# Layer-0 start-up reordered: modulation weights prefetched through the attention pool's slots, norm statistics split from their reduction, projection groups interleaved

A Trainium2 kernel in Tile, reviewed for correctness before it was run.

## The reference

~~~python
import math
import jax, jax.numpy as jnp
from jax import lax
import numpy as np
D_MODEL = 1024
BATCH = 1
SEQ = 256
DEPTH = 2
CTX_LEN = 256
GRID_W = 64
FN_GROUPS = 4
FN_GROUP_DIM = 128
FN_WIDTH = FN_GROUPS * FN_GROUP_DIM
DA_HEADS = 4
DA_HEAD_DIM = 64
DA_V_DIM = 2 * DA_HEAD_DIM
DA_QK_WIDTH = DA_HEADS * 2 * DA_HEAD_DIM
DA_V_WIDTH = DA_HEADS * DA_V_DIM
DA_Q_BLOCK = 128
NA_HEADS = 8
NA_HEAD_DIM = 64
NA_WIDTH = NA_HEADS * NA_HEAD_DIM
NA_ROWS = 8
NA_COLS = 16
NA_Q_BLOCK_W = 16
NA_K_BLOCK_W = 32
ROPE_THETA = 10000.0
ROPE_AXIS_DIM = DA_HEAD_DIM // 2
N_BRANCH = 3
PROJ_SPLITS = (
    FN_WIDTH,
    FN_WIDTH + DA_QK_WIDTH,
    FN_WIDTH + 2 * DA_QK_WIDTH,
    FN_WIDTH + 2 * DA_QK_WIDTH + DA_V_WIDTH,
    FN_WIDTH + 2 * DA_QK_WIDTH + DA_V_WIDTH + NA_WIDTH,
    FN_WIDTH + 2 * DA_QK_WIDTH + DA_V_WIDTH + 2 * NA_WIDTH,
    FN_WIDTH + 2 * DA_QK_WIDTH + DA_V_WIDTH + 3 * NA_WIDTH,
)
PROJ_WIDTH = PROJ_SPLITS[-1] + N_BRANCH * D_MODEL
D_FF = 2816
CONV_W = 3
N_MOD = 6
NORM_EPS = 1e-6
SUBLN_EPS = 1e-5
NEG_INF = -1e30
kernel_name = "hybrid_fnet_diffattn_natten_dit_block"
def rms_norm(x, g, eps=NORM_EPS):
    xf = x.astype(jnp.float32)
    y = xf * lax.rsqrt(jnp.mean(xf * xf, axis=-1, keepdims=True) + eps)
    return (y * g.astype(jnp.float32)).astype(x.dtype)
def modulate(h, shift, scale):
    return h * (1.0 + scale) + shift
def axial_rope_tables(n_tokens):
    t = jnp.arange(n_tokens, dtype=jnp.int32)
    row = (t // GRID_W).astype(jnp.float32)
    col = (t % GRID_W).astype(jnp.float32)
    n_freq = ROPE_AXIS_DIM // 2
    inv = ROPE_THETA ** (-jnp.arange(n_freq, dtype=jnp.float32) / n_freq)
    ang = jnp.stack([row[:, None] * inv, col[:, None] * inv], axis=1)
    return jnp.cos(ang), jnp.sin(ang)
def apply_axial_rope(x, cos, sin):
    shp = x.shape
    xr = x.astype(jnp.float32).reshape(shp[:-1] + (2, 2, ROPE_AXIS_DIM // 2))
    a, b = xr[..., 0, :], xr[..., 1, :]
    cb = cos[None, :, None, None]
    sb = sin[None, :, None, None]
    out = jnp.stack([a * cb - b * sb, a * sb + b * cb], axis=-2)
    return out.reshape(shp).astype(x.dtype)
def dwconv3(x, w, b):
    xp = jnp.pad(x, ((0, 0), (1, 1), (0, 0)))
    return xp[:, :-2] * w[0] + xp[:, 1:-1] * w[1] + xp[:, 2:] * w[2] + b
def fourier_mix(u):
    bsz, n, _ = u.shape
    ug = u.astype(jnp.float32).reshape(bsz, n, FN_GROUPS, FN_GROUP_DIM)
    f = jnp.fft.fft2(ug, axes=(1, 3), norm="ortho").real
    return f.reshape(bsz, n, FN_WIDTH).astype(u.dtype)
def diff_attend(q, k, v, lam):
    s = jnp.einsum('bqhmd,bkhmd->bhmqk', q, k).astype(jnp.float32) * (DA_HEAD_DIM ** -0.5)
    p = jax.nn.softmax(s, axis=-1)
    w = p[:, :, 0] - lam * p[:, :, 1]
    return jnp.einsum('bhqk,bkhe->bqhe', w.astype(v.dtype), v)
def diff_attention_latent(q, k_all, v_all, lam):
    bsz, n, h, m, d = q.shape
    nb = n // DA_Q_BLOCK
    qb = q.reshape(bsz, nb, DA_Q_BLOCK, h, m, d).swapaxes(0, 1)
    out = lax.map(lambda qi: diff_attend(qi, k_all, v_all, lam), qb)
    return out.swapaxes(0, 1).reshape(bsz, n, h, DA_V_DIM)
def softmax_attend(q, k, v):
    s = jnp.einsum('bqhd,bkhd->bhqk', q, k).astype(jnp.float32) * (q.shape[-1] ** -0.5)
    p = jax.nn.softmax(s, axis=-1).astype(v.dtype)
    return jnp.einsum('bhqk,bkhe->bqhe', p, v)
def neighbourhood_attention_latent(q, k, v, k_ctx, v_ctx, rpb):
    bsz, n, h, d = q.shape
    rows = n // GRID_W
    kh = min(NA_ROWS, rows)
    ncb = GRID_W // NA_Q_BLOCK_W
    qg = (q * (d ** -0.5)).reshape(bsz, rows, ncb, NA_Q_BLOCK_W, h, d)
    kg = k.reshape(bsz, rows, GRID_W, h, d)
    vg = v.reshape(bsz, rows, GRID_W, h, d)
    qcol = np.arange(GRID_W).reshape(ncb, NA_Q_BLOCK_W)
    c0 = np.clip(qcol - NA_COLS // 2, 0, GRID_W - NA_COLS)
    kc0 = np.clip(np.arange(ncb) * NA_Q_BLOCK_W - NA_COLS // 2, 0, GRID_W - NA_K_BLOCK_W)
    kcol = kc0[:, None] + np.arange(NA_K_BLOCK_W)
    col_ok = (kcol[:, None, :] >= c0[:, :, None]) & (kcol[:, None, :] < c0[:, :, None] + NA_COLS)
    dc = np.clip(kcol[:, None, :] - qcol[:, :, None] + NA_COLS - 1, 0, 2 * NA_COLS - 2)
    bias_c = rpb.astype(jnp.float32)[:, :, dc]
    bias_c = jnp.where(jnp.asarray(col_ok)[None, None], bias_c, NEG_INF)
    bias_c = jnp.transpose(bias_c, (0, 2, 3, 1, 4))
    kcol_j = jnp.asarray(kcol, dtype=jnp.int32)
    n_lat = kh * NA_K_BLOCK_W
    def one_row(r):
        r0 = jnp.clip(r - kh // 2, 0, rows - kh)
        q_r = lax.dynamic_index_in_dim(qg, r, axis=1, keepdims=False)
        k_rows = lax.dynamic_slice_in_dim(kg, r0, kh, axis=1)
        v_rows = lax.dynamic_slice_in_dim(vg, r0, kh, axis=1)
        k_blk = k_rows[:, :, kcol_j]
        v_blk = v_rows[:, :, kcol_j]
        bias = lax.dynamic_slice_in_dim(bias_c, r0 - r + NA_ROWS - 1, kh, axis=3)
        s_lat = jnp.einsum('bjqhd,bkjwhd->bhjqkw', q_r, k_blk).astype(jnp.float32) + bias
        s_ctx = jnp.einsum('bjqhd,bchd->bhjqc', q_r, k_ctx).astype(jnp.float32)
        s = jnp.concatenate([s_lat.reshape(s_lat.shape[:4] + (n_lat,)), s_ctx], axis=-1)
        p = jax.nn.softmax(s, axis=-1).astype(v.dtype)
        p_lat = p[..., :n_lat].reshape(s_lat.shape)
        p_ctx = p[..., n_lat:]
        o = (jnp.einsum('bhjqkw,bkjwhe->bjqhe', p_lat, v_blk)
             + jnp.einsum('bhjqc,bche->bjqhe', p_ctx, v_ctx))
        return o.reshape(bsz, GRID_W, h * d)
    out = lax.map(one_row, jnp.arange(rows, dtype=jnp.int32))
    return out.swapaxes(0, 1).reshape(bsz, n, h * d)
def mixer(h_lat, h_ctx, w_in, b_gate, w_a, lam_vec, subln_g, w_b, rpb, w_c, w_out,
          lam_init, cos, sin, with_ctx_out):
    bsz = h_lat.shape[0]
    w_fa, w_bq, w_bk, w_bv, w_cq, w_ck, w_cv, w_g = jnp.split(w_in, PROJ_SPLITS, axis=1)
    lv = lam_vec.astype(jnp.float32)
    lam = jnp.exp(jnp.sum(lv[0] * lv[1])) - jnp.exp(jnp.sum(lv[2] * lv[3])) + lam_init
    def da_qk(h, w):
        return (h @ w).reshape(h.shape[0], h.shape[1], DA_HEADS, 2, DA_HEAD_DIM)
    def heads(h, w, nh, dh):
        return (h @ w).reshape(h.shape[0], h.shape[1], nh, dh)
    def diff_post(o):
        return (rms_norm(o, subln_g, SUBLN_EPS) * (1.0 - lam_init)).reshape(bsz, o.shape[1], DA_V_WIDTH)
    def merge(h, fa, db, nc):
        gates = jax.nn.sigmoid(h @ w_g + b_gate)
        g_a, g_b, g_c = jnp.split(gates, N_BRANCH, axis=-1)
        return (g_a * (fa @ w_a) + g_b * (db @ w_b) + g_c * (nc @ w_c)) @ w_out
    kb_c = da_qk(h_ctx, w_bk)
    vb_c = heads(h_ctx, w_bv, DA_HEADS, DA_V_DIM)
    kc_c = heads(h_ctx, w_ck, NA_HEADS, NA_HEAD_DIM)
    vc_c = heads(h_ctx, w_cv, NA_HEADS, NA_HEAD_DIM)
    fa = fourier_mix(h_lat @ w_fa)
    qb = apply_axial_rope(da_qk(h_lat, w_bq), cos, sin)
    kb = apply_axial_rope(da_qk(h_lat, w_bk), cos, sin)
    vb = heads(h_lat, w_bv, DA_HEADS, DA_V_DIM)
    db = diff_post(diff_attention_latent(qb, jnp.concatenate([kb, kb_c], axis=1),
                                         jnp.concatenate([vb, vb_c], axis=1), lam))
    nc = neighbourhood_attention_latent(heads(h_lat, w_cq, NA_HEADS, NA_HEAD_DIM),
                                        heads(h_lat, w_ck, NA_HEADS, NA_HEAD_DIM),
                                        heads(h_lat, w_cv, NA_HEADS, NA_HEAD_DIM),
                                        kc_c, vc_c, rpb)
    y_lat = merge(h_lat, fa, db, nc)
    if not with_ctx_out:
        return y_lat, None
    n_ctx = h_ctx.shape[1]
    fa_c = fourier_mix(h_ctx @ w_fa)
    db_c = diff_post(diff_attend(da_qk(h_ctx, w_bq), kb_c, vb_c, lam))
    nc_c = softmax_attend(heads(h_ctx, w_cq, NA_HEADS, NA_HEAD_DIM), kc_c, vc_c).reshape(bsz, n_ctx, NA_WIDTH)
    y_ctx = merge(h_ctx, fa_c, db_c, nc_c)
    return y_lat, y_ctx
def conv_ffn(h, w_up, conv_w, conv_b, w_down):
    u = dwconv3(h @ w_up, conv_w, conv_b)
    a, b = jnp.split(u, 2, axis=-1)
    return (jax.nn.silu(a) * b) @ w_down
def setup_inputs(seed: int = 0) -> dict:
    key = jax.random.key(seed)
    ks = jax.random.split(key, 24)
    f32 = jnp.float32
    def nrm(k, shape, s):
        return s * jax.random.normal(k, shape, f32)
    L, D = DEPTH, D_MODEL
    return {
        "x": nrm(ks[0], (BATCH, SEQ, D), 1.0),
        "c": nrm(ks[1], (BATCH, D), 1.0),
        "ctx": nrm(ks[2], (BATCH, CTX_LEN, D), 1.0),
        "c_ctx": nrm(ks[3], (D,), 1.0),
        "w_ada": nrm(ks[4], (L, D, N_MOD * D), 0.5 * D ** -0.5),
        "b_ada": nrm(ks[5], (L, N_MOD * D), 0.02),
        "g_mix": 1.0 + nrm(ks[6], (L, D), 0.02),
        "g_ffn": 1.0 + nrm(ks[7], (L, D), 0.02),
        "w_in": nrm(ks[8], (L, D, PROJ_WIDTH), D ** -0.5),
        "b_gate": nrm(ks[9], (L, N_BRANCH * D), 0.02),
        "w_a": nrm(ks[10], (L, FN_WIDTH, D), FN_WIDTH ** -0.5),
        "lam": nrm(ks[11], (L, 4, DA_HEAD_DIM), 0.1),
        "subln_g": 1.0 + nrm(ks[12], (L, DA_V_DIM), 0.02),
        "w_b": nrm(ks[13], (L, DA_V_WIDTH, D), DA_V_WIDTH ** -0.5),
        "rpb": nrm(ks[14], (L, NA_HEADS, 2 * NA_ROWS - 1, 2 * NA_COLS - 1), 0.1),
        "w_c": nrm(ks[15], (L, NA_WIDTH, D), NA_WIDTH ** -0.5),
        "w_out": nrm(ks[16], (L, D, D), D ** -0.5),
        "w_up": nrm(ks[17], (L, D, 2 * D_FF), D ** -0.5),
        "conv_w": nrm(ks[18], (L, CONV_W, 2 * D_FF), CONV_W ** -0.5),
        "conv_b": nrm(ks[19], (L, 2 * D_FF), 0.02),
        "w_down": nrm(ks[20], (L, D_FF, D), D_FF ** -0.5),
        "g_final": 1.0 + nrm(ks[21], (D,), 0.02),
    }
def reference(x, c, ctx, c_ctx, w_ada, b_ada, g_mix, g_ffn, w_in, b_gate, w_a, lam,
              subln_g, w_b, rpb, w_c, w_out, w_up, conv_w, conv_b, w_down, g_final):
    n_tok = x.shape[1]
    cos, sin = axial_rope_tables(n_tok)
    silu_c = jax.nn.silu(c)
    silu_cc = jax.nn.silu(c_ctx)
    h_x = x
    h_c = ctx
    for l in range(DEPTH):
        last = l == DEPTH - 1
        lam_init = 0.8 - 0.6 * math.exp(-0.3 * l)
        mod = (silu_c @ w_ada[l] + b_ada[l])[:, None, :]
        mod_c = silu_cc @ w_ada[l] + b_ada[l]
        sh1, sc1, gt1, sh2, sc2, gt2 = jnp.split(mod, N_MOD, axis=-1)
        csh1, csc1, cgt1, csh2, csc2, cgt2 = jnp.split(mod_c, N_MOD, axis=-1)
        a_x = modulate(rms_norm(h_x, g_mix[l]), sh1, sc1)
        a_c = modulate(rms_norm(h_c, g_mix[l]), csh1, csc1)
        y_x, y_c = mixer(a_x, a_c, w_in[l], b_gate[l], w_a[l], lam[l], subln_g[l], w_b[l],
                         rpb[l], w_c[l], w_out[l], lam_init, cos, sin, not last)
        h_x = h_x + gt1 * y_x
        f_x = modulate(rms_norm(h_x, g_ffn[l]), sh2, sc2)
        h_x = h_x + gt2 * conv_ffn(f_x, w_up[l], conv_w[l], conv_b[l], w_down[l])
        if not last:
            h_c = h_c + cgt1 * y_c
            f_c = modulate(rms_norm(h_c, g_ffn[l]), csh2, csc2)
            h_c = h_c + cgt2 * conv_ffn(f_c, w_up[l], conv_w[l], conv_b[l], w_down[l])
    return rms_norm(h_x, g_final)
_drawn_inputs = setup_inputs
def setup_inputs(seed=0):
    import zlib
    import numpy as np
    out = dict(_drawn_inputs(seed))
    spreads = {}
    factors = {'g_mix': 8.0,
     'g_ffn': 6.693,
     'b_gate': 8.0,
     'lam': 3.766,
     'subln_g': 8.0,
     'rpb': 8.0,
     'conv_b': 7.135,
     'g_final': 2.749}
    for name, (base, spread) in spreads.items():
        noise = np.random.default_rng([zlib.crc32(name.encode()), seed]).standard_normal(out[name].shape)
        drawn = base * np.exp(spread * noise) if base else spread * noise
        out[name] = __import__('jax').numpy.asarray(drawn.astype(out[name].dtype))
    for name, factor in factors.items():
        out[name] = (out[name] * factor).astype(out[name].dtype)
    return out
~~~

## The kernel before

This version passed the check below.

Parts that the change does not touch are left out, as marked.

~~~python
import math
from contextlib import ExitStack
import numpy as np
import concourse.bass as bass
import concourse.tile as tile
from concourse import mybir
from concourse._compat import with_exitstack
F32 = mybir.dt.float32
F32R = mybir.dt.float32r
AF = mybir.ActivationFunctionType
ALU = mybir.AluOpType
AX = mybir.AxisListType
PSUM = bass.MemoryType.PSUM
P = 128
D = 1024
KT = D // P
NL = 2
NTOK = 256
NFF = 22
EPS = 1e-6
SUB_EPS = 1e-5
DN = 4
WOFF = ((0, 0), (32, 48))
WHEN_D, WHEN_N = 1, 2
SWAP16 = [(i + 16) % 32 for i in range(32)]
SM = {}
# ... lines 27 to 31 left out
SMW = -(-_o // 64) * 64
CN = {}
_o = 0
for _n, _w in (("ident", 128), ("ones", 1), ("cos", 256), ("sin", 256), ("dft", 2 * 256), ("dftd", 256)):
    CN[_n] = (_o, _o + _w)
    _o += _w
CNW = -(-_o // 64) * 64
@with_exitstack
def trunk(ctx: ExitStack, tc: tile.TileContext, xT, small, const, lamr, crep, nab, wada, wadaT, wint, wink, winkw, wabc,
          wout, wup, wdn, out):
    nc = tc.nc
    pe, act, dve, pool = nc.tensor, nc.scalar, nc.vector, nc.gpsimd
    cp = ctx.enter_context(tc.tile_pool(name="cp", bufs=1))
    wp = ctx.enter_context(tc.tile_pool(name="wp", bufs=1))
    st = ctx.enter_context(tc.tile_pool(name="st", bufs=1))
    ps = ctx.enter_context(tc.tile_pool(name="ps", bufs=1, space=PSUM))
    NB = {"pp": 2, "sc": 3, "tr": 2, "o": 1}
    def bank(tag):
        return ps.tile([P, 512], F32, tag=tag, name=tag, bufs=NB[tag])
    cyc = ["pp", "sc", "tr", "pp", "sc", "tr", "sc"]
    state = {"wide": True, "i": 0, "lo": dve, "w": 2, "l": 0}
    def big():
        if not state["wide"]:
            return bank("pp")
        state["i"] += 1
        return bank(cyc[state["i"] % 7])
    def stat(n):
        return st.tile([P, 16], F32, tag="st", name="st", bufs=24)[:, :n]
    sm = cp.tile([P, SMW], F32, name="sm")
    cst = cp.tile([P, CNW], F32, name="cst")
    h = cp.tile([P, KT, 512], F32, name="h")
    aH = cp.tile([P, KT, 512], F32R, name="aH")
    aL = cp.tile([P, KT, 512], F32R, name="aL")
    mhalf = cp.tile([P, 64], F32, name="mhalf")
    ones = cp.tile([P, 64], F32, name="ones")
    crs = [cp.tile([P, D], F32, name=f"cr{s}") for s in range(2)]
    mods = [cp.tile([P, 48, 2], F32, name=f"mod{l}") for l in range(NL)]
    gains = [cp.tile([P, 16, 2], F32, name=f"gain{l}") for l in range(NL)]
    lams = [cp.tile([P, 64], F32, name=f"lam{l}") for l in range(NL)]
    def S(name, i=0, n=1):
        a = SM[name][0] + i
        return sm[:, a:a + n]
    def C(name):
        a, b = CN[name]
        return cst[:, a:b]
    ident = C("ident")
    LAT, CTX = slice(0, NTOK), slice(NTOK, 2 * NTOK)
    STR = (LAT, CTX)
    def raw_unit(src, n=1024):
        t = wp.tile([P, 1024], F32, tag="wr", name="wr", bufs=4)
        nc.sync.dma_start(t[:, :n], src)
        return t
    def unit(src, n=1024, off=None):
        t = raw_unit(src, n)
        i = state["w"] = (state["w"] + 1) % 3
        a, b = off or WOFF[state["l"]]
        hi = wp.tile([P, 1088], F32R, tag=f"wh{i}", name=f"w{'abc'[i]}h")[:, a:a + 1024]
        lo = wp.tile([P, 1088], F32R, tag=f"wl{i}", name=f"w{'abc'[i]}l")[:, b:b + 1024]
        act.copy(hi[:, :n], t[:, :n])
        state["lo"].tensor_tensor(out=lo[:, :n], in0=t[:, :n], in1=hi[:, :n].bitcast(F32), op=ALU.subtract)
        return hi, lo
    def ada_group(l, g, nst):
        c = slice(g * 8, g * 8 + 8)
        dve.tensor_tensor(out=mods[l][:, c, 0:nst], in0=mods[l][:, c, 0:nst],
                          in1=S("b_ada", l * 48 + g * 8, 8).unsqueeze(2).broadcast_to([P, 8, nst]), op=ALU.add)
        if g in (1, 4):
            ada_gain(l, g, 0, 8, nst)
    def ada_gain(l, g, h0, n, nst):
        d0 = (0 if g == 1 else 8) + h0
        dve.scalar_tensor_tensor(out=gains[l][:, d0:d0 + n, 0:nst], in0=mods[l][:, g * 8 + h0:g * 8 + h0 + n, 0:nst],
                                 scalar=1.0,
                                 in1=S("g_mix" if g == 1 else "g_ffn", l * 8 + h0, n).unsqueeze(2).broadcast_to(
                                     [P, n, nst]), op0=ALU.add, op1=ALU.mult)
    def ada_piece(q, csil, tmp):
        acc = bank("tr")
        for w in range(2):
            for u in range(2):
                t = raw_unit(wada[q, w, u])
                for j in range(4):
                    pe.matmul(acc[32 * j:32 * j + 32, w * 256:(w + 1) * 256], lhsT=csil[:, 4 * u + j, :],
                              rhs=t[:, j * 256:(j + 1) * 256], start=(u == 0), stop=(u == 1),
                              tile_position=(0, 32 * j), skip_group_check=True)
        part = tmp("o")
        act.copy(part, acc)
        fin = bank("tr")
        for b in range(4):
            pe.transpose(out=fin[:, b * P:(b + 1) * P], in_=part[:, b * P:(b + 1) * P], identity=ident)
        fv = fin.rearrange("p (b j s) -> p b s j", b=4, j=4)
        for w in range(2):
            m0 = 8 * w + 2 * q
            dve.reduce_sum(mods[0][:, m0:m0 + 2, :], fv[:, 2 * w:2 * w + 2, 0:2, :], axis=AX.X)
            dve.tensor_tensor(out=mods[0][:, m0:m0 + 2, :], in0=mods[0][:, m0:m0 + 2, :],
                              in1=S("b_ada", m0, 2).unsqueeze(2).broadcast_to([P, 2, 2]), op=ALU.add)
        ada_gain(0, 1, 2 * q, 2, 2)
    env = {}
    tasks, pend = [], []
    def ada_run():
        (l, g, m, nst), w = pend.pop(0)
        for s in range(nst):
            scr = env["scr"]() if s < nst - 1 else w
            dve.scalar_tensor_tensor(out=scr, in0=w, scalar=1.0, in1=crs[s],
                                     op0=ALU.mult, op1=ALU.mult, accum_out=mods[l][:, m, s:s + 1])
        if m % 8 == 7:
            ada_group(l, g, nst)
    def spare():
        if pend:
            ada_run()
        if tasks:
            t = tasks.pop(0)
            pend.append((t, env["raw"](wadaT[t[0], t[2]])))
    def flush():
        while pend:
            ada_run()
    def ada_plan(l, groups, nst):
        tasks.extend((l, g, m, nst) for g in groups for m in range(g * 8, g * 8 + 8))
    def stat_tile(ss, k, c, tmp, sqa, eng=pool, late=None):
        n = c.stop - c.start
        t0 = c.start // P
        if k == 0:
            act.activation(sqa[:, c], h[:, k, c], AF.Square)
            return
        sq = tmp("rt")[:, :n]
        act.activation(sq, h[:, k, c], AF.Square)
        if k < KT - 1:
            eng.tensor_tensor(out=sqa[:, c], in0=sqa[:, c], in1=sq, op=ALU.add)
            return
        if late is None:
            stat_sum(ss, c, sqa, sq)
        else:
            late.append(lambda: stat_sum(ss, c, sqa, sq))
    def stat_sum(ss, c, sqa, sq):
        n = c.stop - c.start
        t0 = c.start // P
        for x, o in ((sqa, c.start), (sq, 0)):
            for t in range(n // P):
                pe.matmul(ss[:, t0 + t:t0 + t + 1], lhsT=x[:, o + t * P:o + (t + 1) * P], rhs=ones[:, 0:1],
                          start=(x is sqa and t0 + t == 0), stop=(x is sq), skip_group_check=True)
    def rstd(ss, c):
        n = (c.stop - c.start) // P
        t0 = c.start // P
        ms = stat(n)
        dve.tensor_scalar(out=ms, in0=ss[:, t0:t0 + n], scalar1=1.0 / D, scalar2=EPS, op0=ALU.mult, op1=ALU.add)
        rs = stat(n)
        pool.tensor_tensor(out=rs, in0=ms, in1=mhalf[:, :n], op=ALU.pow)
        return rs
    def rstd_bank(ss, c, rb=None):
        n = (c.stop - c.start) // P
        rs = rstd(ss, c)
        rb = big() if rb is None else rb
        for t in range(n):
            pe.matmul(rb[:, t * P:(t + 1) * P], lhsT=rs[:, t:t + 1].broadcast_to([P, P]), rhs=ident,
                      start=True, stop=True)
        return rb
    def norm_tile(rb, off, l, which, k, s, tmp):
        c = STR[s]
        shift = mods[l][:, (0 if which == 0 else 24) + k, s:s + 1]
        t = tmp("rt")[:, :NTOK]
        dve.scalar_tensor_tensor(out=t, in0=h[:, k, c], scalar=gains[l][:, which * 8 + k, s:s + 1],
                                 in1=rb[:, off:off + NTOK], op0=ALU.mult, op1=ALU.mult)
        if k % 2:
            act.activation(t, t, AF.Identity, bias=shift)
            act.copy(aH[:, k, c], t)
            pool.tensor_tensor(out=aL[:, k, c], in0=t, in1=aH[:, k, c].bitcast(F32), op=ALU.subtract)
        else:
            act.activation(aH[:, k, c], t, AF.Identity, bias=shift)
            dve.scalar_tensor_tensor(out=aL[:, k, c], in0=t, scalar=shift, in1=aH[:, k, c].bitcast(F32),
                                     op0=ALU.add, op1=ALU.subtract)
    def norm_mod(ss, l, which, s, tmp):
        rb = rstd_bank(ss, STR[s])
        for k in range(KT):
            norm_tile(rb, 0, l, which, k, s, tmp)
    def residual(l, which, m, acc, s):
        c = STR[s]
        dve.scalar_tensor_tensor(out=h[:, m, c], in0=acc[:, c], scalar=mods[l][:, which + m, s:s + 1],
                                 in1=h[:, m, c], op0=ALU.mult, op1=ALU.add)
    def three(acc, pairs, first=True, last=True):
        n = len(pairs)
        for i, (wH, wL, xH, xL) in enumerate(pairs):
            for z, (a, b) in enumerate(((wH, xH), (wH, xL), (wL, xH))):
                pe.matmul(acc, lhsT=a, rhs=b, start=(first and i == 0 and z == 0),
                          stop=(last and i == n - 1 and z == 2))
    def wk(u, k):
        return u[0][:, k * P:(k + 1) * P], u[1][:, k * P:(k + 1) * P]
    def feat(acc, u, c):
        three(acc[:, c], [(*wk(u, k), aH[:, k, c], aL[:, k, c]) for k in range(KT)])
    def feat_tile(src, T, extra=True):
        u = unit(src)
        acc = big()
        feat(acc, u, slice(0, T))
        if extra:
            spare()
        return acc[:, :T]
    def tok_part(kks, banks, u, s):
        for z in range(2):
            t = 2 * s + z
            acc = banks[s][:, z * 256:z * 256 + 256]
            c = slice(t * P, (t + 1) * P)
            for kk in kks:
                w = slice((kk % 4) * 256, (kk % 4 + 1) * 256)
                for i, (a, b) in enumerate(((aH[:, kk, c], u[0][:, w]), (aH[:, kk, c], u[1][:, w]),
                                            (aL[:, kk, c], u[0][:, w]))):
                    pe.matmul(acc, lhsT=a, rhs=b, start=(kk == 0 and i == 0 and z == 0),
                              stop=(kk == KT - 1 and i == 2), skip_group_check=True)
    def tok_half(l, kh, banks, u, s):
        tok_part(range(4 * kh, 4 * kh + 4), banks, u, s)
    def tok_evac(dst, half, banks):
        for b, bk_ in enumerate(banks):
            act.copy(dst[:, 2 * b:2 * b + 2, half * 256:half * 256 + 256], bk_.rearrange("p (t c) -> p t c", c=256))
    def tok_tiles(l, which, nt, dst, got=(), late=()):
        got = list(got)
        for half in range(2):
            banks = [big() for _ in range(nt // 2)]
            for kh in range(2):
                u = got.pop(0) if got else unit(wink[l, which, half, kh])
                for s in range(nt // 2):
                    tok_half(l, kh, banks, u, s)
            tok_evac(dst, half, banks)
            if half == 0:
                for f in late:
                    f()
    def tok_wide(which, nt, dst, got=(), late=()):
        got = list(got)
        banks = [big() for _ in range(nt)]
        for kq in range(4):
            u = got.pop(0) if got else unit(winkw[which, kq], off=(0, 0))
            for t, acc in enumerate(banks):
                c = slice(t * P, (t + 1) * P)
                for kk in (2 * kq, 2 * kq + 1):
                    w = slice((kk % 2) * 512, (kk % 2 + 1) * 512)
                    for i, (a, b) in enumerate(((aH[:, kk, c], u[0][:, w]), (aH[:, kk, c], u[1][:, w]),
                                                (aL[:, kk, c], u[0][:, w]))):
                        pe.matmul(acc, lhsT=a, rhs=b, start=(kk == 0 and i == 0), stop=(kk == KT - 1 and i == 2))
            if kq == 1:
                for f in late:
                    f()
        for t, acc in enumerate(banks):
            act.copy(dst[:, t, :], acc)
    def bc(x, n):
        return x.unsqueeze(2).broadcast_to([P, x.shape[1], n])
    def weights_T(p, nk, tmp):
        tr = bank("tr")
        for k in range(nk):
            pe.transpose(out=tr[:, k * P:(k + 1) * P], in_=p[:, k * P:(k + 1) * P], identity=ident)
        wT = tmp("wT")
        act.copy(wT[:, :nk * P], tr[:, :nk * P])
        return wT
    def to_feat(src, n):
        tr = bank("tr")
        for b in range(n):
            pe.transpose(out=tr[:, b * P:(b + 1) * P], in_=src[:, b * P:(b + 1) * P], identity=ident)
        return tr[:, :n * P]
    def stack_q(src, T, qs, ql, scale=1.0):
        for e in range(2):
            r, x = slice(64 * e, 64 * e + 64), slice(64 - 64 * e, 128 - 64 * e)
            act.activation(qs[r, e, :T], src[r, :T], AF.Copy, scale=scale)
            act.copy(qs[x, e, :T], qs[r, e, :T].bitcast(F32))
            if scale == 1.0:
                dve.tensor_tensor(out=ql[r, e, :T], in0=src[r, :T], in1=qs[r, e, :T].bitcast(F32), op=ALU.subtract)
            else:
                dve.scalar_tensor_tensor(out=ql[r, e, :T], in0=src[r, :T], scalar=scale,
                                         in1=qs[r, e, :T].bitcast(F32), op0=ALU.mult, op1=ALU.subtract)
    def stack_k(src, ks):
        for e in range(2):
            r, x = slice(64 * e, 64 * e + 64), slice(64 - 64 * e, 128 - 64 * e)
            act.copy(ks[r, e, :], src[r, :])
            dve.tensor_tensor(out=ks[x, e, :], in0=src[r, :], in1=ks[r, e, :].bitcast(F32), op=ALU.subtract)
    def scores(views, qs, ql, ks, tok, keys):
        for e, view in views:
            pe.matmul(view, lhsT=qs[:, e, tok], rhs=ks[:, e, keys], start=True, stop=False)
        for e, view in views:
            pe.matmul(view, lhsT=ql[:, e, tok], rhs=ks[:, e, keys], start=False, stop=True)
    def rope(acc, T, tmp, scale=1.0):
        raw = tmp("rt")
        act.activation(raw[:, :T], acc, AF.Copy, scale=scale)
        sh = tmp("rt")[:, :NTOK]
        dve.stream_shuffle(sh, raw[:, :NTOK], SWAP16)
        pool.tensor_tensor(out=sh, in0=sh, in1=C("sin"), op=ALU.mult)
        dve.tensor_tensor(out=raw[:, :NTOK], in0=raw[:, :NTOK], in1=C("cos"), op=ALU.mult)
        dve.tensor_tensor(out=raw[:, :NTOK], in0=raw[:, :NTOK], in1=sh, op=ALU.add)
        return raw
    def diff_head(m, T, qs, ql, ks, v, lamn, sub, dbH, dbL, tmp, prev):
        nt = T // P
        ob = bank("o")
        ssum = stat(8)
        for tt in range(nt):
            tok = slice(tt * P, (tt + 1) * P)
            nm = stat(2)
            k0 = 0 if tt < 2 else 2
            W = 512 if tt < 2 else 256
            views = [bank("sc")[:, :W] for _ in range(2)]
            pw = [tmp("p")[:, :W] for _ in range(2)]
            scores(list(enumerate(views)), qs, ql, ks, tok, slice(k0 * P, 512))
# ... lines 324 to 357 left out
        return post
    def na_pair(l, m, T, qs, ql, ks, v, ncH, ncL, tmp, prev):
        nt = T // P
        ob = bank("o")
        ssum = stat(8)
        r0 = stat(8)
        def weigh(p, z, w):
            dve.reciprocal(r0[:, z:z + 1], ssum[:, z:z + 1])
            dve.tensor_scalar(out=p, in0=p, scalar1=r0[:, z:z + 1], scalar2=None, op0=ALU.mult)
        def turn(dst, p):
            tr = bank("tr")
            for k in range(4):
                pe.transpose(out=tr[:, k * P:(k + 1) * P], in_=p[:, k * P:(k + 1) * P], identity=ident)
            act.copy(dst, tr.rearrange("p (k q) -> p k q", q=P))
        def mix(c, n, get):
            for k in range(n):
                for e in range(2):
                    hd = 2 * m + e
                    pe.matmul(ob[64 * e:64 * e + 64, c], lhsT=v[:, 4 - n + k, hd * 64:hd * 64 + 64], rhs=get(e, k),
                              start=(k == 0), stop=(k == n - 1), tile_position=(0, 64 * e), skip_group_check=True)
        pts = [tmp("pT").rearrange("p (t k q) -> p t k q", t=2, q=P) for _ in range(2)]
        for e in range(2):
            hd = 2 * m + e
            bt = tmp("nab").rearrange("p (a k) -> p a k", a=2)
            nc.sync.dma_start(bt, nab[l, hd])
            for tt in range(2):
                sb = bank("sc")
                scores([(e, sb)], qs, ql, ks, slice(tt * P, (tt + 1) * P), slice(0, 512))
                dve.tensor_tensor(out=sb[:, :256], in0=sb[:, :256], in1=bt[:, tt, :], op=ALU.add)
                mx = stat(2)
                dve.reduce_max(mx[:, 1:2], sb, axis=AX.X, negate=True)
                p_ = tmp("p")
                z = 2 * tt + e
                env["exp"] = act.activation(p_, sb, AF.Exp, bias=mx[:, 1:2], scale=1.0, accum_out=ssum[:, z:z + 1])
                weigh(p_, z, 512)
                if 2 * e + tt == WHEN_N and prev:
                    prev()
                turn(pts[e][:, tt], p_)
        mix(LAT, 4, lambda e, k: pts[e][:, :, k, :])
        if nt > 2:
            for tt in range(2, nt):
                p_ = tmp("p")
                mx = stat(4)
                views = [(e, bank("sc")[:, :256]) for e in range(2)]
                scores(views, qs, ql, ks, slice(tt * P, (tt + 1) * P), slice(256, 512))
                for e, sb in views:
                    z = 2 * tt + e
                    dve.reduce_max(mx[:, 2 + e:3 + e], sb, axis=AX.X, negate=True)
                    act.activation(p_[:, e * 256:(e + 1) * 256], sb, AF.Exp,
                                   bias=mx[:, 2 + e:3 + e], scale=1.0, accum_out=ssum[:, z:z + 1])
                    weigh(p_[:, e * 256:(e + 1) * 256], z, 256)
                pc = tmp("wT").rearrange("p (k q) -> p k q", q=P)
                turn(pc, p_)
                mix(slice(tt * P, (tt + 1) * P), 2, lambda e, k: pc[:, 2 * e + k, :])
        def post():
            act.copy(ncH[:, m, :T], ob[:, :T])
            dve.tensor_tensor(out=ncL[:, m, :T], in0=ob[:, :T], in1=ncH[:, m, :T].bitcast(F32), op=ALU.subtract)
        post()
        return None
    def fourier(u, s, faH, faL, tmp):
        dft = C("dft").rearrange("p (k c) -> p k c", c=256)
        cd = C("dftd")[:, 0:128]
        sd = C("dftd")[:, 128:256]
        for g in range(0, 4, 2):
            b1 = bank("sc")
            for gg in range(2):
                for k in range(2):
                    pe.matmul(b1[:, gg * 256:gg * 256 + 256], lhsT=u[:, 2 * s + k, (g + gg) * P:(g + gg + 1) * P],
                              rhs=dft[:, k, :], start=(k == 0), stop=(k == 1))
            ab = tmp("o")
            act.copy(ab, b1)
            av = ab.rearrange("p (g c) -> p g c", c=256)
            b2 = bank("tr")
            bv_ = b2.rearrange("p (g c) -> p g c", c=256)
            for gg in range(2):
                pe.matmul(bv_[:, gg, 0:129], lhsT=cd, rhs=av[:, gg, 0:129], start=True, stop=True)
                pe.matmul(bv_[:, gg, 129:256], lhsT=sd, rhs=av[:, gg, 129:256], start=True, stop=True)
            q_ = tmp("rt")[:, :254].rearrange("p (g c) -> p g c", c=127)
            act.copy(q_, bv_[:, :, 129:256])
            f_ = tmp("o").rearrange("p (g c) -> p g c", c=256)
            act.copy(f_[:, :, 0:129:128], bv_[:, :, 0:129:128])
            dve.tensor_tensor(out=f_[:, :, 1:128], in0=bv_[:, :, 1:128], in1=q_, op=ALU.subtract)
            dve.tensor_tensor(out=f_[:, :, 255:128:-1], in0=bv_[:, :, 1:128], in1=q_, op=ALU.add)
            c = STR[s]
            act.copy(faH[:, g:g + 2, c], f_)
            dve.tensor_tensor(out=faL[:, g:g + 2, c], in0=f_, in1=faH[:, g:g + 2, c].bitcast(F32), op=ALU.subtract)
    ss = None
    for l in range(NL):
        last = l == NL - 1
        state["l"] = l
        T = NTOK if last else 512
        ns = T // NTOK
        lam_init = 0.8 - 0.6 * math.exp(-0.3 * l)
        with ExitStack() as lay:
            ap = lay.enter_context(tc.tile_pool(name=f"at{l}", bufs=1))
            def slotA():
                return ap.tile([P, 4, T], F32R, tag="A", name="A", bufs=4)
            dbH, dbL, ncH, ncL = slotA(), slotA(), slotA(), slotA()
            u = ap.tile([P, T // P, 512], F32, name="u")
            if last:
                gp = lay.enter_context(tc.tile_pool(name=f"ag{l}", bufs=1))
            with tc.tile_pool(name=f"ai{l}", bufs=1) as ip:
                BUFS = {"p": 4, "wT": 2, "nab": 2, "o": 2 - (l == 0), "rt": 3, "pT": 2}
                def tmp(tag):
                    return ip.tile([P, T if tag == "o" else 1024 if tag == "pT" else 512], F32, tag=tag, name=tag, bufs=BUFS[tag])
                bv = ip.tile([P, 4, 512], F32, tag="v", name="v", bufs=2)
                cv = ip.tile([P, 4, 512], F32, tag="v", name="v", bufs=2)
                if l == 0:
                    csil = tmp("p")[:, :256].rearrange("p (k c) -> p k c", c=32)
                    nc.sync.dma_start(sm[:, :16], small[:, :16])
                    dve.memset(mhalf, -0.5)
                    dve.memset(ones, 1.0)
                    dve.memset(csil, 0.0)
                    act.activation(csil[:, :, 0:2], S("cT", 0, 16).rearrange("p (k s) -> p k s", s=2), AF.Silu)
                    ss = bank("o")
                    sqa = tmp("p")
                    rbs = tmp("p")
                    def load_x(s):
                        for k in range(0, KT, 4):
                            nc.sync.dma_start(h[:, k:k + 4, STR[s]], xT[:, s, k:k + 4, :])
                    def stats(s):
                        for k in range(KT):
                            stat_tile(ss, k, STR[s], tmp, sqa, dve)
                        rb = rstd_bank(ss, STR[s], bank("tr"))
                        act.copy(rbs[:, STR[s]], rb[:, :NTOK])
                    dst = ((1, 0, bv), (1, 1, bv), (2, 0, cv))
                    banks = [[bank("pp"), bank("pp")], [bank("sc"), bank("sc")], [bank("sc"), None]]
                    def norms(k0, s):
                        for k in (k0, k0 + 1):
                            norm_tile(rbs, s * NTOK, 0, 0, k, s, tmp)
                    def toks(k0, s):
                        for uu, bb in zip(units, banks):
                            tok_part((k0, k0 + 1), bb, uu, s)
                    load_x(0)
                    nc.sync.dma_start(cst[:, :129], const[:, :129])
                    nc.sync.dma_start(sm[:, 16:], small[:, 16:])
                    ada_piece(0, csil, tmp)
                    stats(0)
                    norms(0, 0)
                    units = [unit(wink[l, which, half, 0]) for which, half, d in dst]
                    load_x(1)
                    toks(0, 0)
                    stats(1)
                    banks[2][1] = bank("o")
                    norms(0, 1)
                    ada_piece(1, csil, tmp)
                    toks(0, 1)
                    for s in range(2):
                        norms(2, s)
                    ada_piece(2, csil, tmp)
                    for uu, bb in zip(units, banks):
                        for s in range(2):
                            tok_part((2, 3), bb, uu, s)
                    units = [unit(wink[l, which, half, 1]) for which, half, d in dst]
                    for s in range(2):
                        norms(4, s)
                    ada_piece(3, csil, tmp)
                    for s in range(2):
                        toks(4, s)
                    for s in range(2):
                        norms(6, s)
                    nc.sync.dma_start(cst[:, 129:], const[:, 129:])
                    for (which, half, d), uu, bb in zip(dst, units, banks):
                        for s in range(2):
                            tok_part((6, 7), bb, uu, s)
                        tok_evac(d, half, bb)
                    state["wide"] = False
                    bb = [big(), big()]
                    for kh in range(2):
                        uu = unit(wink[l, 2, 1, kh])
                        for s in range(2):
                            tok_half(l, kh, bb, uu, s)
                    tok_evac(cv, 1, bb)
                    for s in range(2):
                        nc.sync.dma_start(crs[s], crep[:, s, :])
                        act.activation(crs[s], crs[s], AF.Silu)
                else:
                    tok_wide(0, T // P, u, env["fa"], late)
                    norm_mod(ss, l, 0, 1, tmp)
                    tok_wide(1, 4, bv)
                    tok_wide(2, 4, cv)
                    state["wide"] = False
                lt = tmp("rt")[:, :256]
                nc.sync.dma_start(lt, lamr[l])
                lv = lt.rearrange("p (a b d) -> p a b d", b=2, d=64)
                pr = tmp("rt")[:, :128].rearrange("p (a d) -> p a d", d=64)
                dve.tensor_tensor(out=pr, in0=lv[:, :, 0, :], in1=lv[:, :, 1, :], op=ALU.mult)
                ls = lams[l]
                dve.reduce_sum(ls[:, 0:2], pr, axis=AX.X)
                act.activation(ls[:, 2:4], ls[:, 0:2], AF.Exp)
                dve.scalar_tensor_tensor(out=ls[:, 4:5], in0=ls[:, 3:4], scalar=-lam_init, in1=ls[:, 2:3],
                                         op0=ALU.add, op1=ALU.subtract)
                dve.tensor_scalar(out=ls[:, 5:6], in0=S("subln", l), scalar1=1.0 - lam_init, scalar2=None,
                                  op0=ALU.mult)
                lamn, sub = ls[:, 4:5], ls[:, 5:6]
                if last:
                    nbg = ls[:, 16:24]
                    dve.tensor_scalar(out=nbg, in0=S("b_gate", l * 24 + 8, 8), scalar1=-1.0, scalar2=None, op0=ALU.mult)
                items = [(kind, m) for m in range(4) for kind in range(2)]
                if last:
                    items[5:7] = [(0, 3), (1, 2)]
                ready = []
                qls = [ip.tile([P, 2, T], F32R, name=f"ql{i}") for i in range(2)]
                for t in qls:
                    pool.memset(t.bitcast(F32), 0.0)
                def project(kind, m):
                    qs = ip.tile([P, 2, T], F32R, tag="qs", name="qs", bufs=2)
                    ks = ip.tile([P, 2, 512], F32R, tag="ks", name="ks", bufs=2)
                    ql = qls[len(ready) % 2]
                    ka = feat_tile(wint[l, 8 * kind + 4 + m], 512)
                    qa = feat_tile(wint[l, 8 * kind + m], T)
                    if kind == 0:
                        stack_k(rope(ka, 512, tmp), ks)
                        stack_q(rope(qa, T, tmp, 0.125), T, qs, ql)
                    else:
                        stack_k(ka, ks)
                        stack_q(qa, T, qs, ql, scale=0.125)
                    ready.append((qs, ql, ks))
                project(*items[0])
                post = None
                for i, (kind, m) in enumerate(items):
                    if i + 1 < 8:
# ... lines 580 to 582 left out
                    prev = post
                    qkv = (*ready[i], cv if kind else bv)
                    if kind == 0:
                        post = diff_head(m, T, *qkv, lamn, sub, dbH, dbL, tmp, prev)
                    else:
                        post = na_pair(l, m, T, *qkv, ncH, ncL, tmp, prev)
                    if last:
                        ga = feat_tile(wint[l, 16 + 6 * (i // 2) + 2 + i % 2], T)
                        env["end"] = [env["exp"], act.activation(h[:, i, CTX], ga, AF.Exp, scale=-1.0, bias=nbg[:, i:i + 1])]
                        pool.tensor_scalar(out=h[:, i, CTX], in0=h[:, i, CTX], scalar1=1.0, scalar2=None, op0=ALU.add)
                        dve.reciprocal(h[:, i, CTX], h[:, i, CTX])
                if post:
                    post()
            if not last:
                gp = lay.enter_context(tc.tile_pool(name=f"ag{l}", bufs=1))
            def gtmp(tag):
                return gp.tile([P, 512 if tag == "o" else T], F32, tag=tag, name=tag, bufs=3)
            faH = gp.tile([P, 4, T], F32R, name="faH")
            faL = gp.tile([P, 4, T], F32R, name="faL")
            mg = [gp.tile([P, 4, T], F32, tag="m", name="m", bufs=2) for _ in range(2)]
            br = ((faH, faL), (dbH, dbL), (ncH, ncL))
            def branch(jp, b):
                ub = unit(wabc[l, jp, b])
                prs = [big()[:, :T] for _ in range(2)]
                for z in range(2):
# ... lines 608 to 618 left out
            if l == 0:
                def araw(src):
                    t = gp.tile([P, D], F32, tag="ar", name="ar", bufs=2)
                    nc.sync.dma_start(t, src)
                    return t
                env["scr"] = lambda: gtmp("o").bitcast(mybir.dt.bfloat16)
                env["raw"] = araw
                ada_plan(0, (2, 3, 4, 5), 2)
                ada_plan(1, (1, 0), 2)
                ada_plan(1, (2, 3, 4, 5), 1)
            state["wide"] = True
            for jp in range(4):
                for b in (2, 0) if last else (1, 2, 0):
                    prs = branch(jp, b)
                    spare()
                    for z in range(2):
# ... lines 635 to 637 left out
                        acc = feat_tile(wint[l, 16 + 6 * jp + 2 * b + z], T)
                        with ExitStack() as behind:
                            for e in env["end"] if last else ():
                                behind.enter_context(tc.issue_after(e.ins))
                            act.activation(sg, acc, AF.Sigmoid, bias=S("b_gate", l * 24 + b * 8 + j))
                        if b == 1:
                            dve.tensor_tensor(out=m_, in0=prs[z], in1=sg, op=ALU.mult)
                        else:
                            t = gtmp("o")[:, :T]
                            dve.tensor_tensor(out=t, in0=prs[z], in1=sg, op=ALU.mult)
                            pool.tensor_tensor(out=m_, in0=m_, in1=t, op=ALU.add)
            for j in range(8):
                m_ = mg[j // 4][:, j % 4, :]
# ... lines 651 to 690 left out
        with tc.tile_pool(name=f"ff{l}", bufs=1) as fp:
            def tmp(tag):
                return fp.tile([P, 512], F32, tag="t", name="t", bufs=5)
            if last:
                gB = fp.tile([P, NFF, 2 * T], F32R, name="gB")
                gH, gL = gB[:, :, :T], gB[:, :, T:]
            else:
                gH = fp.tile([P, NFF, T], F32R, name="gH")
                gL = fp.tile([P, NFF, T], F32R, name="gL")
# ... lines 700 to 725 left out
            sqa = fp.tile([P, 512], F32, name="sqa")
            KS = ((0, 8), (8, 16), (16, 22))
# ... lines 728 to 810 left out
def kernel(**inputs):
    import concourse.bacc as _bacc
    from concourse.bass_utils import run_bass_kernel_spmd as _run
    I = {k: np.asarray(v) for k, v in inputs.items()}
# ... lines 815 to 831 left out
    def mtiles(w):
        L, K, M = w.shape
# ... lines 834 to 853 left out
    for name, a in host.items():
        arrays[f"in_{name}"] = cc(a)
        args.append(nc.dram_tensor(f"in_{name}", a.shape, mybir.dt.from_np(a.dtype), kind="ExternalInput").ap())
    args.append(nc.dram_tensor("out_dram", (NTOK, D), F32, kind="ExternalOutput").ap())
# ... lines 858 to 862 left out
~~~

## The change

The change restructures the opening of the first layer so that DMA, ScalarE, VectorE and TensorE overlap better. The modulation weights get their own prefetched tiles in the still unused "A" slots. `unit` is split into load and hi/lo conversion, and `ada_piece` into a multiply half and a finish half with projection matmuls between them. The context stream's statistics get their own PSUM bank, and their reduction is queued behind the latent stream's first projections. The zero fill of the `ql` tiles moves to the start of the layer.

~~~diff
--- before.py
+++ after.py
@@ -81,9 +81,10 @@
         t = wp.tile([P, 1024], F32, tag="wr", name="wr", bufs=4)
         nc.sync.dma_start(t[:, :n], src)
         return t
     def unit(src, n=1024, off=None):
-        t = raw_unit(src, n)
+        return halves(raw_unit(src, n), n, off)
+    def halves(t, n=1024, off=None):
         i = state["w"] = (state["w"] + 1) % 3
         a, b = off or WOFF[state["l"]]
         hi = wp.tile([P, 1088], F32R, tag=f"wh{i}", name=f"w{'abc'[i]}h")[:, a:a + 1024]
         lo = wp.tile([P, 1088], F32R, tag=f"wl{i}", name=f"w{'abc'[i]}l")[:, b:b + 1024]
@@ -101,19 +102,20 @@
         dve.scalar_tensor_tensor(out=gains[l][:, d0:d0 + n, 0:nst], in0=mods[l][:, g * 8 + h0:g * 8 + h0 + n, 0:nst],
                                  scalar=1.0,
                                  in1=S("g_mix" if g == 1 else "g_ffn", l * 8 + h0, n).unsqueeze(2).broadcast_to(
                                      [P, n, nst]), op0=ALU.add, op1=ALU.mult)
-    def ada_piece(q, csil, tmp):
+    def ada_mul(q, wa, csil, tmp):
         acc = bank("tr")
         for w in range(2):
             for u in range(2):
-                t = raw_unit(wada[q, w, u])
                 for j in range(4):
                     pe.matmul(acc[32 * j:32 * j + 32, w * 256:(w + 1) * 256], lhsT=csil[:, 4 * u + j, :],
-                              rhs=t[:, j * 256:(j + 1) * 256], start=(u == 0), stop=(u == 1),
+                              rhs=wa[w][:, u, j * 256:(j + 1) * 256], start=(u == 0), stop=(u == 1),
                               tile_position=(0, 32 * j), skip_group_check=True)
         part = tmp("o")
         act.copy(part, acc)
+        return part
+    def ada_fin(q, part):
         fin = bank("tr")
         for b in range(4):
             pe.transpose(out=fin[:, b * P:(b + 1) * P], in_=part[:, b * P:(b + 1) * P], identity=ident)
         fv = fin.rearrange("p (b j s) -> p b s j", b=4, j=4)
@@ -157,16 +159,16 @@
             return
         if late is None:
             stat_sum(ss, c, sqa, sq)
         else:
-            late.append(lambda: stat_sum(ss, c, sqa, sq))
-    def stat_sum(ss, c, sqa, sq):
+            late.append(lambda first=0: stat_sum(ss, c, sqa, sq, first))
+    def stat_sum(ss, c, sqa, sq, first=0):
         n = c.stop - c.start
         t0 = c.start // P
         for x, o in ((sqa, c.start), (sq, 0)):
             for t in range(n // P):
                 pe.matmul(ss[:, t0 + t:t0 + t + 1], lhsT=x[:, o + t * P:o + (t + 1) * P], rhs=ones[:, 0:1],
-                          start=(x is sqa and t0 + t == 0), stop=(x is sq), skip_group_check=True)
+                          start=(x is sqa and t0 + t == first), stop=(x is sq), skip_group_check=True)
     def rstd(ss, c):
         n = (c.stop - c.start) // P
         t0 = c.start // P
         ms = stat(n)
@@ -229,10 +231,11 @@
             for kk in kks:
                 w = slice((kk % 4) * 256, (kk % 4 + 1) * 256)
                 for i, (a, b) in enumerate(((aH[:, kk, c], u[0][:, w]), (aH[:, kk, c], u[1][:, w]),
                                             (aL[:, kk, c], u[0][:, w]))):
-                    pe.matmul(acc, lhsT=a, rhs=b, start=(kk == 0 and i == 0 and z == 0),
-                              stop=(kk == KT - 1 and i == 2), skip_group_check=True)
+                    e = pe.matmul(acc, lhsT=a, rhs=b, start=(kk == 0 and i == 0 and z == 0),
+                                  stop=(kk == KT - 1 and i == 2), skip_group_check=True)
+        return e
     def tok_half(l, kh, banks, u, s):
         tok_part(range(4 * kh, 4 * kh + 4), banks, u, s)
     def tok_evac(dst, half, banks):
         for b, bk_ in enumerate(banks):
@@ -451,9 +454,8 @@
         with ExitStack() as lay:
             ap = lay.enter_context(tc.tile_pool(name=f"at{l}", bufs=1))
             def slotA():
                 return ap.tile([P, 4, T], F32R, tag="A", name="A", bufs=4)
-            dbH, dbL, ncH, ncL = slotA(), slotA(), slotA(), slotA()
             u = ap.tile([P, T // P, 512], F32, name="u")
             if last:
                 gp = lay.enter_context(tc.tile_pool(name=f"ag{l}", bufs=1))
             with tc.tile_pool(name=f"ai{l}", bufs=1) as ip:
@@ -461,60 +463,100 @@
                 def tmp(tag):
                     return ip.tile([P, T if tag == "o" else 1024 if tag == "pT" else 512], F32, tag=tag, name=tag, bufs=BUFS[tag])
                 bv = ip.tile([P, 4, 512], F32, tag="v", name="v", bufs=2)
                 cv = ip.tile([P, 4, 512], F32, tag="v", name="v", bufs=2)
+                qls = [ip.tile([P, 2, T], F32R, name=f"ql{i}") for i in range(2)]
+                for t, eng in zip(qls, (dve, pool)):
+                    eng.memset(t.bitcast(F32), 0.0)
                 if l == 0:
                     csil = tmp("p")[:, :256].rearrange("p (k c) -> p k c", c=32)
                     nc.sync.dma_start(sm[:, :16], small[:, :16])
-                    dve.memset(mhalf, -0.5)
                     dve.memset(ones, 1.0)
+                    pool.memset(mhalf, -0.5)
                     dve.memset(csil, 0.0)
                     act.activation(csil[:, :, 0:2], S("cT", 0, 16).rearrange("p (k s) -> p k s", s=2), AF.Silu)
-                    ss = bank("o")
-                    sqa = tmp("p")
-                    rbs = tmp("p")
+                    rbs = [tmp("wT")[:, :NTOK] for _ in range(2)]
                     def load_x(s):
                         for k in range(0, KT, 4):
                             nc.sync.dma_start(h[:, k:k + 4, STR[s]], xT[:, s, k:k + 4, :])
                     def stats(s):
+                        ss = bank("tr" if s else "o")
+                        sqa = tmp("nab")
+                        late = []
                         for k in range(KT):
-                            stat_tile(ss, k, STR[s], tmp, sqa, dve)
-                        rb = rstd_bank(ss, STR[s], bank("tr"))
-                        act.copy(rbs[:, STR[s]], rb[:, :NTOK])
+                            stat_tile(ss, k, STR[s], tmp, sqa, dve, late=late)
+                        return ss, sqa, late
+                    def stat_end(s, ss, sqa, late):
+                        late[0](2 * s)
+                        rs = rstd(ss, STR[s])
+                        rb = bank("tr")
+                        for t in range(2):
+                            pe.matmul(rb[:, t * P:(t + 1) * P], lhsT=rs[:, t:t + 1].broadcast_to([P, P]), rhs=ident,
+                                      start=True, stop=True)
+                        act.copy(rbs[s], rb[:, :NTOK])
+                    def ada_load(q):
+                        ts = [ap.tile([P, 2, 1024], F32, tag="A", name="wa", bufs=4) for _ in range(2)]
+                        for w in range(2):
+                            for x in range(2):
+                                nc.sync.dma_start(ts[w][:, x, :], wada[q, w, x])
+                        return ts
                     dst = ((1, 0, bv), (1, 1, bv), (2, 0, cv))
                     banks = [[bank("pp"), bank("pp")], [bank("sc"), bank("sc")], [bank("sc"), None]]
                     def norms(k0, s):
                         for k in (k0, k0 + 1):
-                            norm_tile(rbs, s * NTOK, 0, 0, k, s, tmp)
-                    def toks(k0, s):
-                        for uu, bb in zip(units, banks):
-                            tok_part((k0, k0 + 1), bb, uu, s)
+                            norm_tile(rbs[s], 0, 0, 0, k, s, tmp)
+                    def toks(k0, s, i0=0, i1=3):
+                        for i in range(i0, i1):
+                            e = tok_part((k0, k0 + 1), banks[i], units[i], s)
+                        return e
+                    def both(k0, i0=0, i1=3):
+                        for i in range(i0, i1):
+                            for s in range(2):
+                                toks(k0, s, i, i + 1)
                     load_x(0)
+                    wa = [ada_load(0)]
                     nc.sync.dma_start(cst[:, :129], const[:, :129])
                     nc.sync.dma_start(sm[:, 16:], small[:, 16:])
-                    ada_piece(0, csil, tmp)
-                    stats(0)
+                    raws = [raw_unit(wink[l, which, half, 0]) for which, half, d in dst[:1]]
+                    load_x(1)
+                    raws += [raw_unit(wink[l, which, half, 0]) for which, half, d in dst[1:]]
+                    wa += [ada_load(1)]
+                    first = stats(0)
+                    part = ada_mul(0, wa[0], csil, tmp)
+                    stat_end(0, *first)
+                    ada_fin(0, part)
+                    units = [halves(raws[0])]
                     norms(0, 0)
-                    units = [unit(wink[l, which, half, 0]) for which, half, d in dst]
-                    load_x(1)
-                    toks(0, 0)
-                    stats(1)
                     banks[2][1] = bank("o")
+                    units += [halves(raws[1])]
+                    toks(0, 0, 0, 1)
+                    second = stats(1)
+                    units += [halves(raws[2])]
+                    end = toks(0, 0, 1, 3)
+                    with tc.issue_after(end.ins):
+                        stat_end(1, *second)
+                    wa += [ada_load(2)]
+                    raws = [raw_unit(wink[l, which, half, 1]) for which, half, d in dst]
+                    wa += [ada_load(3)]
                     norms(0, 1)
-                    ada_piece(1, csil, tmp)
+                    part = ada_mul(1, wa[1], csil, tmp)
                     toks(0, 1)
+                    ada_fin(1, part)
                     for s in range(2):
                         norms(2, s)
-                    ada_piece(2, csil, tmp)
-                    for uu, bb in zip(units, banks):
-                        for s in range(2):
-                            tok_part((2, 3), bb, uu, s)
-                    units = [unit(wink[l, which, half, 1]) for which, half, d in dst]
+                    both(2, 0, 1)
+                    part = ada_mul(2, wa[2], csil, tmp)
+                    both(2, 1, 2)
+                    ada_fin(2, part)
+                    both(2, 2, 3)
                     for s in range(2):
                         norms(4, s)
-                    ada_piece(3, csil, tmp)
-                    for s in range(2):
-                        toks(4, s)
+                    units = [halves(t) for t in raws]
+                    both(4, 0, 1)
+                    part = ada_mul(3, wa[3], csil, tmp)
+                    both(4, 1, 2)
+                    ada_fin(3, part)
+                    both(4, 2, 3)
                     for s in range(2):
                         norms(6, s)
                     nc.sync.dma_start(cst[:, 129:], const[:, 129:])
                     for (which, half, d), uu, bb in zip(dst, units, banks):
@@ -536,8 +578,9 @@
                     norm_mod(ss, l, 0, 1, tmp)
                     tok_wide(1, 4, bv)
                     tok_wide(2, 4, cv)
                     state["wide"] = False
+                dbH, dbL, ncH, ncL = slotA(), slotA(), slotA(), slotA()
                 lt = tmp("rt")[:, :256]
                 nc.sync.dma_start(lt, lamr[l])
                 lv = lt.rearrange("p (a b d) -> p a b d", b=2, d=64)
                 pr = tmp("rt")[:, :128].rearrange("p (a d) -> p a d", d=64)
@@ -556,11 +599,8 @@
                 items = [(kind, m) for m in range(4) for kind in range(2)]
                 if last:
                     items[5:7] = [(0, 3), (1, 2)]
                 ready = []
-                qls = [ip.tile([P, 2, T], F32R, name=f"ql{i}") for i in range(2)]
-                for t in qls:
-                    pool.memset(t.bitcast(F32), 0.0)
                 def project(kind, m):
                     qs = ip.tile([P, 2, T], F32R, tag="qs", name="qs", bufs=2)
                     ks = ip.tile([P, 2, 512], F32R, tag="ks", name="ks", bufs=2)
                     ql = qls[len(ready) % 2]
~~~

## The check

The check is the build for the chip, then a run in the instruction-level simulator with its race detector on. The run must end, and the outputs must be finite and agree with the reference within bounds. The ways it can end:

A. it passes
B. a data race: two accesses to the same memory (SBUF, PSUM or DRAM) that nothing orders, a PSUM bank conflict among them
C. a semaphore race: a wait that different increments can meet, or an increment or clear that is not ordered with a wait and can change what the wait sees
D. deadlock or hang: instructions wait on each other for ever, whether the build finds the cycle, the simulator stops, or the run times out
E. NaN or inf turns up in an output or on the way
F. wrong values: finite, but they differ from the reference by more than the check allows
G. a read of memory that was never written or still holds another tile's data, or an access out of bounds
H. the build refuses the kernel: no space, an operand or instruction that the hardware rules do not allow, or a check of the builder such as low-precision accumulation
I. the chip stops the program with an error

## The review, before the run

**Slots of tag "A" (highest risk).** `ada_load` takes two tiles a call, so four calls use eight tiles over `bufs=4`.
- Loads 0 and 1 fill all four slots. Load 2 needs `wa[0]`, whose readers in `ada_mul(0)` come earlier in the code.
- Load 3 needs `wa[1]`, whose readers in `ada_mul(1)` come later in the code. This is a cycle only if `ada_mul(1)` needs something behind load 3.
- `ada_mul(1)` needs `wa[1]`, `csil`, a "tr" bank and the single "o" temporary, which `ada_fin(0)` frees. All of their loads precede load 3 on the sync queue, as do `raws` and `load_x(1)`. No cycle results, even if the DMA blocks its queue.
- `dbH, dbL, ncH, ncL` follow after `ada_mul(3)` has read the last `wa`. `[P, 2, 1024]` and `[P, 4, 512]` are both 8 KiB, so the pool does not grow.

**PSUM "tr", two banks.** First writes in order: acc0, rb0, fin0, ss1, rb1, acc1, fin1, and so on.
- ss1 waits for `act.copy(rbs[0], ...)`, and rb1 waits for the reductions of fin0. acc1 waits for the VectorE read of ss1 in `rstd`.
- At most two are live at a time, and each release depends only on earlier code.

**PSUM "o", one bank.** The statistics of stream 0 use it. `banks[2][1] = bank("o")` is first written in `toks(0, 1)`, after that read. Stream 1 moved to "tr", so the two do not clash.

**Accumulate flags.** The Trainium skill's page "PSUM — Partial Sum Buffer" says that a starting matmul clears the written bits of its bank in the quadrants it writes.
- Stream 1 now has a fresh bank with columns 2 and 3. `late[0](2 * s)` passes `first=2`, so `t0 + t == first` sets start on column 2. Column 3 then overwrites a cleared bit, and the `sq` pass accumulates.
- Stream 0 passes 0. The later `f()` calls keep the default 0, as before.
- In `tok_part`, z=0 still clears before z=1 writes.

**Projection coverage.**
- k 0,1: s=0 by `toks(0, 0, 0, 1)` and `toks(0, 0, 1, 3)`, s=1 by `toks(0, 1)`.
- k 2,3 and 4,5: three `both` calls each, covering i=0..2 and both streams.
- k 6,7: the old loop.
- Each (bank, stream, k) occurs once. `units` changes to the second half only after `both(2, 2, 3)`.

**Modulation before use.** `ada_fin(q)` produces shift and gain for k=2q and 2q+1. `ada_fin(0)` precedes `norms(0, 0)`, and 1, 2 and 3 precede `norms(2)`, `norms(4)` and `norms(6)`.

**`issue_after(end.ins)`.** `end` is the last latent matmul of bank index 2. Its call needs `units[1]`, `units[2]`, and `aH` and `aL` of stream 0, and nothing from `stat_end(1)`. The `.ins` use matches the existing `e.ins`.

**SBUF temporaries.**
- The last `sq` is held in one of three "rt" slots until `stat_end`, and nothing between takes an "rt".
- Both `rbs` use the two "wT" slots and both `sqa` use the two "nab" slots. These tags exist anyway in layer 0, so there is no added space.
- "wr" sees six loads over four slots. The reused ones are freed by earlier `halves` calls.
- `sqa` of stream 1 is written and read only at 256:512.

**Early `ql` fill in layer 1 (least trust).** The memsets now precede `tok_wide`, whose `late` calls appear to read feed-forward tiles after their pool closed. If the addresses overlap, the memset must wait for those reads. Releases depend on every accessor, and the `late` matmuls do not need `ql`, so the fill is only delayed. By size, `ql` probably falls over `gL`, but omitted lines prevent exact addresses.

**Scope and numerics.** The outer `ss` is no longer set in the layer-0 opening. The old one held the only "o" bank, which `diff_head` reuses, so later code must allocate its own. The arithmetic is unchanged, only reordered.

Chances: A 84, B 2, C 1, D 5, E 1, F 2, G 2, H 3, I 0.
Forecast: A.

## The result

The version passed the check. It also gave the right result on a Trainium2 chip.

## Why

Nothing was run with a part left out, so the pass shows that the whole version holds. The reasons below come from the code.

**"A" slots.** Each `ada_load` takes two tiles of tag "A" with `bufs=4`, so loads 0 and 1 fill the tag. Load 2 stands after `ada_mul(0, wa[0], csil, tmp)`, which frees its slots. Load 3, the waiter, stands earlier in code than `ada_mul(1, wa[1], csil, tmp)`, whose reads free the slots it wants. The wait points forward, but nothing points back. `ada_mul(1)` needs `wa[1]`, `csil`, a "tr" bank and the one "o" temporary, and every load behind these precedes load 3 on the sync queue. If that queue's order were fixed as written, a load needed by the matmuls of `ada_mul(1)` and issued after load 3 could have closed a cycle (not run).

`dbH, dbL, ncH, ncL` take the same tag after the last `wa` has been read. `[P, 2, 1024]` and `[P, 4, 512]` have the same size in layer 0.

**Start flag of stream 1.** Before, both streams used one bank: the start on column 0 cleared it, and columns 2 and 3 relied on that. Now stream 1 has a "tr" bank that earlier tiles used. `late[0](2 * s)` hands over 2, and `start=(x is sqa and t0 + t == first)` fires on column 2, since `t0` is 2. Column 3 then finds its bits clear and overwrites, and the `sq` pass adds. With the default 0, no matmul of stream 1 would start the bank, and its sums would hang on the written bits that earlier tiles left at columns 2 and 3 (not run).

**"tr" and "o".** First writes in "tr" run acc0, rb0, fin0, ss1, rb1, acc1, fin1. Each reuse waits for a read that stands earlier in code: ss1 waits for the copy into `rbs[0]`, rb1 for the reductions of fin0, and acc1 for the read of ss1 in `rstd`. Each `ada_mul` comes after the previous `ada_fin`, so a single "o" temporary suffices. The PSUM bank "o" is read by `rstd` for stream 0 before `toks(0, 1)` first writes `banks[2][1]`.

**The issue edge.** `with tc.issue_after(end.ins):` puts the PE work of `stat_end(1, *second)` behind the last matmul of `toks(0, 0, 1, 3)`. The matmuls of that call read only latent `aH` and `aL` and units whose loads are issued earlier. Had `toks(0, 1)` been placed before `stat_end(1)` to supply `end`, it would have read context tiles of `aH` and `aL` that `norms(0, 1)` can form only after `stat_end(1)` has written `rbs[1]` (not run).

**Modulation matmuls.** `for w`, then `for u`, is kept. The start of w=1 clears bits over the w=0 columns, but both of those contributions are in by then. With `u` outside, the first contribution to w=0 would have been overwritten (not run).

**Coverage.** Each (bank, stream, k pair) is visited once. `ada_fin(q)` supplies tiles 2q and 2q+1 before the `norms` call that uses them.

**Zero fill.** `stack_q` writes only the rows `r` of `ql`, and no printed line after the fill writes the other half. The fill therefore stays valid from its earlier place.

**Not settled.** The layer-1 addresses of `ql` and the left-out lines that set up `late` and `ss` are not shown. Nor is there any timing, so whether the new order is faster is open.

## On a chip

The version also gave the right result on a Trainium2 chip, but one good run does not by itself show independence from what an earlier kernel left in PSUM. The Trainium skill's page "PSUM — Partial Sum Buffer" says that the written bits persist from one kernel to the next, so a group without a start could depend on them. By the printed code the new stream 1 statistics do start their bank.

## The review in hindsight

The forecast was right. Two steps decided it. One placed load 3 before `ada_mul(1)` in code and then listed what `ada_mul(1)` needs, finding that "all of their loads precede load 3 on the sync queue". The other evaluated the start condition with numbers: "`late[0](2 * s)` passes `first=2`, so `t0 + t == first` sets start on column 2."

There is one weak step. "By size, `ql` probably falls over `gL`" is a guess about addresses that the printed lines do not support. The review marked it as uncertain, and its argument rested instead on the `late` matmuls not needing `ql`.

The list of needs for `ada_mul(1)` covers that call. The earlier `norms(0, 1)` puts no work on TensorE and the matmuls of `ada_mul(1)` read nothing that it writes, so the review did not need to list it.

## What to carry to other kernels

When a prefetch is placed before the last reader of the slot it wants, list everything that reader needs, and check that none of it is queued behind the prefetch. When an accumulation moves from a shared PSUM bank to its own, check which matmul now starts that bank, since a condition such as "column 0" may never be true there. When work is ordered behind a named instruction, check that this instruction does not depend on that work.
